# A change to a kernel

A Trainium2 kernel in raw Bass. Each change is traced through the code before it is run; then its result is given, and at the end why.

## The inputs

From the reference program:

~~~python
D_MODEL = 1024
BATCH = 1
SEQ = 256
DEPTH = 2
DEC_BATCH = 8
DEC_SEQ = 4
PAST_LEN = 1024
PAGE_SIZE = 128
N_EVEN = (DEPTH + 1) // 2
N_ODD = DEPTH // 2
D_FF = 2816
EPS = 1e-6
H_A = 8
DH_A = 64
H_IDX = 16
D_IDX = 64
TOPK_MAX = 256
IDX_Q_BLOCK = 64
H_B = 8
DH_B = 64
R_DECAY = 64
R_AAA = 64
R_GATE = 128
D_B_IN = 3 * H_B * DH_B + R_DECAY + R_AAA + R_GATE
LNX_EPS = 64e-5
H_C = 4
DK_C = 64
DV_C = 128
ROPE_BASE = 10000.0
H_D = 4
DK_D = 64
DV_D = 128
CONV_W = 4
CHUNK = 64
D_AB_IN = 3 * H_A * DH_A + H_IDX * D_IDX + D_IDX + H_IDX + D_B_IN
D_AB_OUT = H_A * DH_A + H_B * DH_B
D_CD_IN = 2 * H_C * DK_C + 2 * H_C * DV_C + 2 * H_D * DK_D + 2 * H_D * DV_D + 2 * H_D
D_CD_OUT = H_C * DV_C + H_D * DV_D
kernel_name = 'hybrid_dsa_rwkv7_retnet_mlstm_step'
F32 = jnp.float32
~~~

The reference program's inputs, by name, type and shape:

~~~text
x_prompt: float32 [1, 256, 1024]
x_sample: float32 [8, 4, 1024]
cache_k: float32 [1, 80, 128, 8, 64]
cache_v: float32 [1, 80, 128, 8, 64]
cache_kidx: float32 [1, 80, 128, 64]
state_rwkv: float32 [1, 8, 8, 64, 64]
state_shift: float32 [1, 8, 1792]
state_ret: float32 [1, 8, 4, 64, 128]
state_mlstm_C: float32 [1, 8, 4, 128, 64]
state_mlstm_n: float32 [1, 8, 4, 64]
state_mlstm_m: float32 [1, 8, 4]
state_conv: float32 [1, 8, 3, 512]
page_table: int32 [8, 8]
norm_g: float32 [2, 6, 1024]
ffn_wg: float32 [2, 2, 1024, 2816]
ffn_wu: float32 [2, 2, 1024, 2816]
ffn_wd: float32 [2, 2, 2816, 1024]
ab_w_in: float32 [1, 1024, 4432]
ab_w_out: float32 [1, 1024, 1024]
kidx_g: float32 [1, 64]
rwkv_mu: float32 [1, 1792]
rwkv_w0: float32 [1, 512]
rwkv_w2: float32 [1, 64, 512]
rwkv_a0: float32 [1, 512]
rwkv_a2: float32 [1, 64, 512]
rwkv_g2: float32 [1, 128, 512]
rwkv_kk: float32 [1, 512]
rwkv_ka: float32 [1, 512]
rwkv_rk: float32 [1, 8, 64]
rwkv_lnx_g: float32 [1, 512]
rwkv_lnx_b: float32 [1, 512]
cd_w_in: float32 [1, 1024, 3080]
cd_w_out: float32 [1, 1024, 1024]
ret_gn: float32 [1, 4, 128]
conv_w: float32 [1, 4, 512]
conv_b: float32 [1, 512]
mlstm_if_b: float32 [1, 2, 4]
mlstm_gn: float32 [1, 4, 128]
~~~

## The kernel

This version passes the check below. Parts that the changes do not touch are left out, as marked.

~~~python
from collections import namedtuple
from contextlib import ExitStack
import numpy as np
import concourse.bass as bass
from concourse import mybir
F32 = mybir.dt.float32
I32 = mybir.dt.int32
ALU = mybir.AluOpType
ACT = mybir.ActivationFunctionType
AX_X = mybir.AxisListType.X
P = 128
D_MODEL, D_FF = 1024, 2816
KT = D_MODEL // P
FT = D_FF // P
TP = 256
NB, TS = 8, 4
NS = NB * TS
NT = TP + NS
# ... lines 19 to 25 left out
class Chip:
    def __init__(self, nc, ctx, ins, outs):
# ... lines 28 to 38 left out
        size = RING * 2 * KT * P * 4
# ... lines 40 to 46 left out
        self.ident = sb("ident", [P, P])
        self.ones = sb("ones", [P, P])
        self.half_ones = sb("half_ones", [P, P])
# ... lines 50 to 71 left out
        psum = ctx.enter_context(nc.psum_tensor("psum", [P, 8, BANK], F32))
        self.banks = [psum[:, i] for i in range(8)]
        self.two_banks = [psum[:, 2 * b:2 * b + 2] for b in range(3)]
    def place(self, name, shape, dt, ctx):
        offset, size = self.top, 4 * int(np.prod(shape[1:]))
# ... lines 77 to 189 left out
class Pre:
# ... lines 191 to 196 left out
    def act_high(self, act, n):
        c = self.c
        act.activation(c.xhi[:, n], c.x[:, n], ACT.Copy, scale=c.gains[:, self.gain, n:n + 1]).then_inc(c.xhi_made, 1)
# ... lines 200 to 226 left out
    def pe(self, pe, bank):
        c = self.c
        pe.wait_ge(c.sq_added, 3 * (self.nth + 1))
        pe.matmul(bank[:, 0:NT], c.ones[:, :], self.sqsum[:, :], start=True, stop=True).then_inc(c.pre_sum, 1)
QT = NT // 4
TILES = ((0, 1), (1, 2), (2, 4), (4, 6), (6, 8))
class Tail:
# ... lines 234 to 277 left out
    def dve(self, dve):
        c = self.c
        dve.wait_ge(c.post_sd, self.done + 1)
        dve.reciprocal(self.rpost[:, :], self.sd[:, :]).then_inc(c.post_inverse, 1)
# ... lines 282 to 372 left out
def ffn_stage(c, f, pre, next_gain, prefetch):
# ... lines 374 to 444 left out
    def scalar(act):
# ... lines 446 to 451 left out
        for n in range(KT):
# ... lines 453 to 456 left out
            act.activation(yg[:, n], c.banks[4 + n % 2][:, 0:NT], ACT.Copy, scale=c.gains[:, gain, n:n + 1]).then_inc(y_done, 1)
        tail.act(act, c.banks[6])
    def vector(dve):
        def scale(u, i=0):
# ... lines 461 to 530 left out
def project_pe(c, pe, z_done, npairs, first, pre):
    def one(u, i=0):
# ... lines 533 to 537 left out
        for half in range(2):
# ... lines 539 to 574 left out
def project_values(c, pe, pair, tile_done, tiles=(0, 1, 2), ks=range(KT)):
    pe.wait_ge(c.pair_split, pair + 2)
    for i in tiles:
        t0, n = TOK[i]
        for k in ks:
            cols = slice(t0, t0 + n)
# ... lines 581 to 585 left out
TOK = ((0, P), (P, P), (TP, NS))
def token_rstd_pe(c, pe, rt_sum):
    for i, (t0, n) in enumerate(TOK):
        mm = pe.matmul(c.banks[7][0:n, i:i + 1], c.rstd[0:1, t0:t0 + n], c.ones[0:1, 0:1], start=True, stop=True)
    mm.then_inc(rt_sum, 1)
CH = 5
L = 64
# ... lines 593 to 600 left out
def recurrence(c, z, ymix, ymix_lo, idx, A, par, zlast, shared, pages, small, out):
    nc = c.nc
    S = {}
# ... lines 604 to 608 left out
        S[n] = c.stage_sem(n + "_rk")
# ... lines 610 to 645 left out
    B = c.banks
# ... lines 647 to 649 left out
    def half(q):
        return slice(q * 64, q * 64 + 64)
# ... lines 652 to 668 left out
    def restricted_keys(pool):
        pool.wait_ge(S["x_out"], N_POWERS)
        for h in range(HP):
            pool.tensor_tensor(BKb[:, h], BKt[:, 4, h].rearrange("p (a n) -> p a n", a=1).to_broadcast([P, NB, P]),
                               bmask.rearrange("p (b a) -> p b a", a=1).to_broadcast([P, NB, P]), ALU.mult).then_inc(S["ub_done"], 1)
# ... lines 674 to 678 left out
    def mixing(pool):
# ... lines 680 to 683 left out
        def step(out_, in0, in1, op):
# ... lines 685 to 732 left out
    def inputs(dve, ln):
# ... lines 734 to 751 left out
        def scaled(slot_of, a):
            for q in range(2):
                for c0, c1, n in ((0, 4, L), (4, 5, NS)):
                    cols = slice(c0 * L, c0 * L + (c1 - c0) * n)
# ... lines 756 to 764 left out
        dve.reciprocal(rows8, rows8).then_inc(S["inverse_done"], 1)
# ... lines 766 to 775 left out
    def chunks(dve, ln):
# ... lines 777 to 857 left out
        for h in range(HP):
            dve.wait_ge(S["mean_sum"], h + 1)
            dve.scalar_tensor_tensor(e2[:, h], B[h][:, 0:NT], -1.0 / 64, yT[:, h], ALU.mult, ALU.add).then_inc(S["yc_done"], 1)
        sample_state(0)
        dve.wait_ge(S["yc_done"], HP)
# ... lines 863 to 867 left out
        dve.reciprocal(rows8, rows8).then_inc(S["inverse_done"], 1)
# ... lines 869 to 893 left out
    def decays(act):
# ... lines 895 to 897 left out
        act.activation(e3, e3, ACT.Exp).then_inc(S["w_done"], 1)
        act.activation(e1, e2, ACT.Exp).then_inc(S["w_done"], 1)
        act.wait_ge(S["w_done"], 2)
        act.activation(e2, e2, ACT.Exp, scale=-1.0).then_inc(S["w_done"], 1)
        act.wait_ge(S["kk_max"], 2)
        act.activation(rows8, rows8, ACT.Sqrt).then_inc(S["root_done"], 1)
    def chunks_out(act):
        for h in range(HP):
            act.wait_ge(S["lora_sum"], 2 * HP + h + 1)
            act.activation(Gt[:, h], free[h][:, 0:NT], ACT.Copy).then_inc(S["lora_out"], 1)
# ... lines 908 to 915 left out
        for c_ in range(CH):
            act.wait_ge(S["act_grp"], CH + c_ + 1)
            act.activation(BKt[:, c_], B[1 + (CH + c_) % 3][:, :].rearrange("p (h l) -> p h l", h=HP), ACT.Copy).then_inc(S["act_out"], 1)
        for c_ in range(CH):
            act.wait_ge(S["dve_grp"], 16 + c_)
            act.activation(AKV[:, c_], B[4 + (15 + c_) % 2][:, 0:256].rearrange("p (h n) -> p h n", h=HP), ACT.Copy).then_inc(S["act_out"], 1)
        n = 0
        for it in range(1, 6):
            src, dst = (it - 1) % 2, it % 2
            for g, (m0, m1) in enumerate(GROUPS[it > 1]):
# ... lines 926 to 928 left out
                act.activation(PW[dst][:, m0:m1], B[g][:, 0:w].rearrange("p (m n) -> p m n", n=L), ACT.Copy).then_inc(S["pw_out"], 1)
                if it < 5:
                    act.wait_ge(S["pwt_sum"], n)
                    act.activation(PWT[dst][:, m0:m1], B[3 + g][:, 0:w].rearrange("p (m n) -> p m n", n=L), ACT.Copy).then_inc(S["pwt_out"], 1)
        for h in range(HP):
            act.activation(e3[:, h], Gt[:, h], ACT.Copy, scale=lng[:, h:h + 1]).then_inc(S["lora_out"], 1)
        act.wait_ge(S["i0_sum"], 1)
        act.activation(I0[:, :, :, :], B[5][:, 0:256].rearrange("p (h a t) -> p h a t", h=HP, a=2), ACT.Copy).then_inc(S["i0_out"], 1)
# ... lines 937 to 941 left out
        def outputs(c_, n, bank):
            act.wait_ge(S["y_sum"], n)
            w = L if c_ < 4 else NS
            act.activation(yT[:, :, c_ * L:c_ * L + w], B[bank][:, 0:HP * w].rearrange("p (h t) -> p h t", h=HP), ACT.Copy).then_inc(S["y_out"], 1)
# ... lines 946 to 959 left out
        for h in range(HP):
            act.wait_ge(S["yc_done"], h + 1)
            act.activation(f2[:, h], e2[:, h], ACT.Square).then_inc(S["yc_sq"], 1)
        act.wait_ge(S["i0_sum"], 2)
        act.activation(rows8, B[6][0:8, 0:NT], ACT.Sqrt, scale=1.0 / 64, bias=c.eps[0:8, 3:4]).then_inc(S["root_done"], 1)
# ... lines 965 to 991 left out
    def value_products(pe):
# ... lines 993 to 999 left out
        for c_ in range(CH):
# ... lines 1001 to 1003 left out
            for q in range(2):
                lo = (1 - q) * 64
                for h in range(HP):
                    mm = pe.matmul(B[1 + c_ % 3][lo:lo + n, h * L:h * L + L], v[:, h, c_ * L:c_ * L + n],
                                   c.ident[:, half(q)], start=True, stop=True)
            mm.then_inc(S["act_grp"], 1)
    def chunk_products(pe):
        pe.wait_ge(S["bk_done"], 1)
        for c_ in range(CH):
            pe.wait_ge(S["act_out"], CH + c_ - 2)
            for h in range(HP):
                mm = pe.transpose(B[1 + (CH + c_) % 3][:, h * P:h * P + P], BK[:, h, c_].rearrange("p a l -> p (a l)"), c.ident[:, :])
# ... lines 1016 to 1050 left out
        for it in range(1, 6):
# ... lines 1052 to 1057 left out
            for g, (m0, m1) in enumerate(groups):
# ... lines 1059 to 1074 left out
            for g, (m0, m1) in enumerate(groups):
# ... lines 1076 to 1089 left out
        for h in range(HP):
            pe.matmul(B[h][:, 0:NT], c.half_ones[:, :], e2[:, h], start=True, stop=True).then_inc(S["kk_sum"], 1)
# ... lines 1092 to 1100 left out
        both = [(h, q) for h in range(HP) for q in range(2)]
# ... lines 1102 to 1118 left out
        def inner(c_, bank, n=L):
# ... lines 1120 to 1135 left out
        for h, q in both:
            mm = pe.matmul(B[4][q * 64:q * 64 + NS, h * L:h * L + L], I0[half(q), h, 0], c.ident[half(q), half(q)], start=True, stop=True)
# ... lines 1138 to 1155 left out
        for h, q in both:
            mm = pe.matmul(B[7][half(q), h * NS:h * NS + NS], c.ident[half(q), half(q)], I0[half(q), h, 1], start=False, stop=True, skip_group_check=True)
# ... lines 1158 to 1166 left out
        for h in range(HP):
            pe.matmul(B[h][:, 0:NT], c.half_ones[:, :], yT[:, h], start=True, stop=True).then_inc(S["mean_sum"], 1)
# ... lines 1169 to 1180 left out
        pe.wait_ge(S["yc_done"], HP)
# ... lines 1182 to 1228 left out
def dsa_stage(c, z, vtok, ymix, ymix_lo, idx, pre, joined):
# ... lines 1230 to 1235 left out
    S = {n: c.stage_sem(n + "_ds") for n in (
        "ki_sq", "ki_sum", "ki_sd", "ki_done", "wi_done", "qi_done", "qz_zero", "qz_done",
        "ip_sum", "ip_rel", "ip_acc", "is_sum", "is_rel", "is_used", "is_out",
        "tp_max", "tp_rep", "mp_done", "q_moved", "ts_max", "ts_rep", "ms_done",
        "sp_sum", "ri_done", "nb_done", "sp_exp", "pn_done", "pt_sum", "pt_out", "op_sum", "op_out",
        "ks_sum", "ks_out", "mb_sum", "mb_done", "ss_nb", "ss_exp", "ss_norm", "st_sum", "st_out", "pv_sum", "pv_out", "kv_used")}
    kv_landed = [c.stage_sem(f"kv_landed{i}") for i in range(6)]
    S["par_loaded"] = idx.par_loaded
    with ExitStack() as ctx:
# ... lines 1245 to 1296 left out
        B = c.banks
        q, k, qz_src, ki = z[:, 0:4], z[:, 4:8], z[:, 8:16], z[:, 30]
        def half(u):
            return slice(u * 64, u * 64 + 64)
        def quarter(s):
            return slice(s * NS, s * NS + NS)
# ... lines 1303 to 1368 left out
        def tensor(pe):
# ... lines 1370 to 1385 left out
            pe.matmul(B[0][:, 0:NT], c.half_ones[:, :], kisq[:, :], start=True, stop=True).then_inc(S["ki_sum"], 1)
            pe.wait_ge(S["par_loaded"], 112)
            for t in range(2):
                pe.matmul(B[1][:, t * 16:t * 16 + 16], z[0:16, 31, t * P:t * P + P], c.ident[0:16, 0:16], start=True, stop=True)
# ... lines 1390 to 1431 left out
            def probs_out(h):
# ... lines 1433 to 1435 left out
                for kt in range(2):
                    for t in range(2):
                        mm = pe.transpose(B[2 + h % 2][:, kt * TP + t * P:kt * TP + t * P + P], pa[:, h % 2, t, kt * P:kt * P + P], c.ident[:, :])
# ... lines 1439 to 1449 left out
            def key_scores(g):
# ... lines 1451 to 1458 left out
                for ch, (c0, w) in enumerate(CHUNKS):
# ... lines 1460 to 1467 left out
            for h in range(8):
# ... lines 1469 to 1475 left out
                for t in range(2):
                    mm = pe.matmul(out[t], c.ident[:, :], mp[:, t], start=False, stop=True, skip_group_check=True)
# ... lines 1478 to 1497 left out
            def weights_transposed(g):
                pe.wait_ge(S["ss_norm"], g + 1)
                for m in range(3):
# ... lines 1501 to 1503 left out
                    for j in range(4 * m, min(4 * m + 4, 9)):
                        w = P if j < 8 else NS
                        mm = pe.transpose(B[m][0:w, (j - 4 * m) * P:(j - 4 * m + 1) * P], sc[:, g, j * P:j * P + w], c.ident[:, :])
                    mm.then_inc(S["st_sum"], 1)
            def heads_transposed(g):
                pe.wait_ge(S["pv_out"], g + 1)
                for h in range(HP):
                    mm = pe.transpose(B[6 * g][:, h * P:h * P + P], pa_flat[:, g, h * P:h * P + P], c.ident[:, :])
                mm.then_inc(S["pv_sum"], 1)
            def sample_values(seqs, js):
                g = seqs[0] // 4
                for j in js:
                    for b in seqs:
                        cols = slice(32 * (b % 4), 32 * (b % 4) + 32)
                        if j < NPG:
                            mm = pe.matmul(B[5 + g][cols, :], pts[:, g, j, cols], page_of(VALUE_SLOTS[b], j), start=(j == 0), stop=False)
                        else:
                            mm = pe.matmul(B[5 + g][cols, :], pts[0:NS, g, 8, cols], vtok[0:NS, 2, :], start=False, stop=True)
# ... lines 1522 to 1546 left out
        def pt_out(act, h):
# ... lines 1548 to 1550 left out
            act.activation(pt[:, h % 2], B[2 + h % 2][:, :].rearrange("p (k n) -> p k n", k=2), ACT.Copy).then_inc(S["pt_out"], 1)
        def scalar(act):
# ... lines 1553 to 1561 left out
            def value_rows(i):
                n = TOK[i][1]
# ... lines 1564 to 1567 left out
                act.activation(vtok[0:n, i], B[4 + i][0:n, :], ACT.Copy, scale=rt[0:n, i:i + 1]).then_inc(v_done, 1)
# ... lines 1569 to 1571 left out
            for i, (t0, n) in enumerate(TOK):
                act.activation(rt[0:n, i:i + 1], B[7][0:n, i:i + 1], ACT.Copy).then_inc(rt_ready, 1)
            act.wait_ge(rt_ready, 3)
            act.wait_ge(S["ki_sum"], 1)
            act.activation(kisd[:, :], B[0][:, 0:NT], ACT.Sqrt, scale=1.0 / 64, bias=c.eps[:, 0:1]).then_inc(S["ki_sd"], 1)
# ... lines 1577 to 1592 left out
            def keys_out(g):
                for ch, (c0, w) in enumerate(CHUNKS):
                    act.wait_ge(S["ks_sum"], 4 * g + 4)
                    act.activation(sc[:, g, c0:c0 + w], B[5 + ch][:, 0:w], ACT.Copy).then_inc(S["ks_out"], 1)
            def norm(h):
                act.wait_ge(S["ri_done"], h + 1)
                for t in range(2):
                    ins = act.activation(pa[:, h % 2, t], pa[:, h % 2, t], ACT.Copy, scale=ri[:, h % 2, t:t + 1])
                ins.then_inc(S["pn_done"], 1)
            for h in range(8):
# ... lines 1603 to 1605 left out
                for t in range(2):
                    ins = act.activation(pa[:, h % 2, t], B[h % 2][:, t * TP:(t + 1) * TP], ACT.Exp, scale=SCALE_A, bias=nb_[:, h % 2, t:t + 1],
# ... lines 1608 to 1617 left out
            for g in range(2):
                act.wait_ge(S["ss_nb"], g + 1)
                act.activation(sc[:, g], sc[:, g], ACT.Exp, scale=SCALE_A, bias=nbs[:, g:g + 1], accum_out=rss[:, g:g + 1]).then_inc(S["ss_exp"], 1)
            def weights_out(g):
                for m in range(3):
                    act.wait_ge(S["st_sum"], 3 * g + m + 1)
                    if m < 2:
                        act.activation(pts[:, g, 4 * m:4 * m + 4], B[m][:, :].rearrange("p (j r) -> p j r", j=4), ACT.Copy).then_inc(S["st_out"], 1)
                    else:
                        act.activation(pts[0:NS, g, 8], B[m][0:NS, 0:P], ACT.Copy).then_inc(S["st_out"], 1)
            def values_out(g):
                act.wait_ge(S["kv_used"], NB + 2 * g + 3)
                act.activation(pa_flat[:, g], B[5 + g][:, :], ACT.Copy).then_inc(S["pv_out"], 1)
# ... lines 1631 to 1637 left out
        def vector(dve):
            def ln(ins):
                c.link(dve, "dve", ins)
# ... lines 1641 to 1643 left out
            ln(dve.reciprocal(kisd[:, :], kisd[:, :]))
# ... lines 1645 to 1647 left out
            dve.tensor_tensor(wsel[:, :, :], wmask[:, :, :], B[1][:, 32:64].rearrange("p (a n) -> p a n", a=1).to_broadcast([P, 4, NS]),
# ... lines 1649 to 1693 left out
            def norm(h):
                bf = h % 2
                dve.wait_ge(S["sp_exp"], h + 1)
                dve.reciprocal(ri[:, bf], rs[:, bf]).then_inc(S["ri_done"], 1)
# ... lines 1698 to 1740 left out
            def select():
                dve.tensor_scalar(n_equal[:, :], n_above[:, :], -1.0, float(KS), ALU.mult, ALU.add)
                ln(dve.tensor_tensor_scan(rank[:, :], c.ones[0:NS, 0:1].to_broadcast([NS, KEYS]), iss[:, :], 0.0, ALU.mult, ALU.add))
# ... lines 1744 to 1766 left out
            def masked(g):
                for ch, (c0, w) in enumerate(CHUNKS):
# ... lines 1769 to 1776 left out
            def divided(g):
                dve.wait_ge(S["ss_exp"], g + 1)
                ln(dve.reciprocal(ris[:, g:g + 1], rss[:, g:g + 1]))
# ... lines 1780 to 1797 left out
ST_COLS = 384
EXT = 3 + TP
class CdParams:
    def __init__(self, c, ctx):
# ... lines 1802 to 1816 left out
        self.sel = sb("sel", [P, 4, P])
# ... lines 1818 to 1826 left out
def cd_stage(c, z, vtok, ymix, ymix_lo, params, pre, out):
# ... lines 1828 to 1834 left out
    S = {n: c.sem(n + "_cm") for n in (
        "n_loaded", "rs_loaded", "c_loaded", "rot_sum", "rope_done", "qdec_done", "ext_pad", "conv_out", "conv_done", "silu_done",
        "gate_x", "gate_ln", "gate_arg", "gate_exp", "s_sum", "s_out", "kt_sum", "kt_out", "y_sum", "y_out", "rp_sum", "rp_out",
        "vb_done", "rn_sum", "rn_out", "gut_sum", "m_sum", "e_arg", "e_exp", "qk_sum", "a_done", "emj_sum", "emj_out", "sq_sum", "qsc_done",
        "wt_sum", "c_kept", "kd_sum", "kd_out", "num_sum", "h_done", "cp_sum", "cp_out", "kb_done", "cn_sum", "cn_out", "n_sum", "n_out",
        "mean_sum", "yc_done", "yc_sq", "var_sum", "var_sd", "var_rows", "var_all", "var_used", "gates_done", "padded")}
    with ExitStack() as ctx:
# ... lines 1842 to 1846 left out
        head_cols, head_rows, sel, selq, rows, m0, bm, convT = p_.head_cols, p_.head_rows, p_.sel, p_.selq, p_.rows, p_.m0, p_.bm, p_.convT
        gn, tap, g4 = par[:, 0:8], par[:, 8:28].rearrange("p (a i) -> p a i", i=5), par[:, 28:30]
        spare = c.ring[:, :].rearrange("p s a k m -> p (s a k m)")
        c0 = c.in_pair_hi("c0_cm", [P, NB, 4, 64], 0)[:, :, :, :]
        rs0 = spare[:, 4096:6144].rearrange("p (b h e) -> p b h e", b=NB, h=2)
        c0t = spare[:, 6144:8192].rearrange("p (b h e) -> p b h e", b=NB, h=2)
        ext = ymix[:, :].rearrange("p k t -> p (k t)")[:, 8 * NT - 4 * 315:8 * NT].rearrange("p (a n) -> p a n", a=4)
        spare2 = c.down[:, :].rearrange("p s k m -> p (s k m)")
        scT = spare2[:, 0:8 * ST_COLS].rearrange("p (h n) -> p h n", h=8)
        E = spare2[:, 8 * ST_COLS:12 * ST_COLS].rearrange("p (h n) -> p h n", h=4)
# ... lines 1857 to 1863 stand in the diff
        clast = sb("clast", [P, 4, 3 * (1 + NB)])
        g_rows = sb("g", [P, 9, NT])
        g, gem_rows = g_rows[0:4], g_rows[:, 7]
        gx, gn_, ge, gb, gu, gM, gsc, gem, gws = (g[:, j] for j in range(9))
        negM_rows = sb("negM", [P, NT])
        negM = negM_rows[0:4]
        sd_rows = (negM_rows[:, :], gem_rows)
        car, mnew = sb("car", [4, NB]), sb("mnew", [4, 1 + NB])
        scs = sb("scs", [NS, 8, NS])
        Es = sb("Es", [NS, 4, NS])
# ... lines 1874 to 1880 stand in the diff
        KB_rows = VB_rows[:, :].rearrange("p a b e -> p (a b e)").rearrange("p (h b d) -> p h b d", h=4, b=NB)
        VB, KB = VB_rows[0:NS], KB_rows[0:NS]
        hN = c.xscratch
        yc, ysq = c.xscratch2, z[:, 0:8]
        rsp = spare2[:, 4608:4864].rearrange("p (h e) -> p h e", h=2)
        csp = spare2[:, 4864:5120].rearrange("p (h d) -> p h d", h=4)
        nsp = spare2[0:1, 5120:5376]
        B = c.banks
        vc, vd = vtok[:, 0:3], vtok[:, 3:6]
        Q, K, GC, OG = z[:, 0:2], z[:, 2:4], z[:, 4:8], z[:, 12:16]
        def half(u):
            return slice(u * 64, u * 64 + 64)
# ... lines 1893 to 1896 left out
        def sync(sp):
# ... lines 1898 to 1912 left out
            sp.dma_start(c0t, c.ins["c0t"]).then_inc(S["c_loaded"], 16)
# ... lines 1914 to 1925 left out
            sp.wait_ge(S["num_sum"], 4)
# ... lines 1927 to 1936 left out
        def gpsimd(pool):
            pool.wait_ge(z_done, 1)
            for i, pad in enumerate((negM_rows[:, :], gem_rows, kw[:, 2], vd[NS:64, 2], vd[64:P, 2])):
# ... lines 1940 to 1946 left out
        def vector(dve):
            def ln(ins):
                c.link(dve, "dve", ins)
            def take(u):
                dve.wait_ge(c.pair_done, first + u + 1)
                dve.tensor_tensor(z[:, 2 * u:2 * u + 2], c.two_banks[bank_pair(u, 0 if u < RING else 1)][:, :, 0:NT],
                                  c.rstd[:, :].rearrange("p (a t) -> p a t", a=1).to_broadcast([P, 2, NT]), ALU.mult).then_inc(z_done, 1)
# ... lines 1954 to 1982 left out
            for i in range(4):
                dve.wait_ge(S["rot_sum"], i + 1)
                dve.tensor_tensor(tmp[:, 0], z[:, i], cs[:, 0], ALU.mult)
                ln(dve.tensor_tensor(tmp[:, 1], B[i][:, 0:NT], cs[:, 1], ALU.mult))
                dve.tensor_tensor(z[:, i], tmp[:, 0], tmp[:, 1], ALU.add).then_inc(S["rope_done"], 1)
# ... lines 1988 to 1999 left out
            dve.tensor_tensor(seqs(gsc), m0[:, 1:].rearrange("p (b a) -> p b a", a=1).to_broadcast([4, NB, TS]), seqs(gM), ALU.subtract)
            ln(dve.tensor_tensor(gem, gb, gM, ALU.add))
            dve.tensor_scalar(gws[:, 0:TP], gu[:, 0:TP], gM[:, TP - 1:TP], None, ALU.subtract)
            dve.tensor_tensor(seqs(gws), seqs(gu), gM[:, SEQ::TS].rearrange("p (b a) -> p b a", a=1).to_broadcast([4, NB, TS]), ALU.subtract)
            dve.tensor_tensor(car[:, :], m0[:, 1:], gM[:, SEQ::TS], ALU.subtract)
            dve.tensor_copy(mnew[:, 0:1], gem[:, TP - 1:TP])
            dve.tensor_copy(mnew[:, 1:], gem[:, SEQ::TS]).then_inc(S["gate_arg"], 1)
# ... lines 2007 to 2017 left out
            for h in range(4):
                dve.wait_ge(S["s_sum"], h + 1)
                dve.tensor_tensor(scT[:, h, 0:TP], B[h][:, 0:TP], dmask[:, h], ALU.mult)
                dve.tensor_tensor(scT[:, h, TP:ST_COLS], B[h][:, TP:ST_COLS], dmask[:, h, 0:P], ALU.mult)
                dve.tensor_tensor(scs[:, h], B[h][0:NS, ST_COLS:ST_COLS + NS], dms[:, h], ALU.mult).then_inc(S["s_out"], 1)
            for i in range(4):
                for a in range(4):
                    for dst, src in ((cacc[:, a, 0:TP], ext[:, a, 3 - i:3 - i + TP]), (seqs(cacc[:, a]), es[:, a, :, 3 - i:7 - i])):
# ... lines 2026 to 2032 left out
            def ret_values(hp):
                if hp:
                    dve.wait_ge(S["rn_sum"], 1)
                for p_ in range(2):
                    h = 2 * hp + p_
                    last = dve.tensor_tensor(VB[:, p_], vc[0:NS, 2, h * P:h * P + P].rearrange("p (a e) -> p a e", a=1).to_broadcast([NS, NB, P]),
                                             bm[:, :].rearrange("p (b a) -> p b a", a=1).to_broadcast([NS, NB, P]), ALU.mult)
# ... lines 2040 to 2045 left out
            for i, (t0, n) in enumerate(TOK):
                last = dve.tensor_tensor(kw[0:n, i].rearrange("p (h d) -> p h d", h=4),
                                         B[4 + i // 2][0:n, (i % 2) * 256:(i % 2) * 256 + 256].rearrange("p (h d) -> p h d", h=4),
                                         wS[0:n, i].rearrange("p (h a) -> p h a", a=1).to_broadcast([n, 4, 64]), ALU.mult)
# ... lines 2050 to 2053 left out
            for h in range(4):
# ... lines 2055 to 2057 left out
                dve.scalar_tensor_tensor(E[:, h, TP:ST_COLS], bk[:, P:TP], guT[:, 1, h:h + 1], lmask[:, 0:P], ALU.add, ALU.min)
# ... lines 2059 to 2064 left out
            def weigh_scores(h):
# ... lines 2066 to 2068 left out
                dve.scalar_tensor_tensor(scT[:, 4 + h], bk[:, 0:ST_COLS], 0.125, E[:, h], ALU.mult, ALU.mult)
                dve.scalar_tensor_tensor(scs[:, 4 + h], bk[0:NS, ST_COLS:ST_COLS + NS], 0.125, Es[:, h], ALU.mult, ALU.mult).then_inc(S["a_done"], 1)
# ... lines 2071 to 2074 left out
            for h in range(4):
                dve.wait_ge(S["mean_sum"], h + 1)
                dve.scalar_tensor_tensor(yc[:, h], B[h][:, 0:NT], -1.0 / P, hN[:, h], ALU.mult, ALU.add).then_inc(S["yc_done"], 1)
# ... lines 2078 to 2080 left out
            dve.wait_ge(S["sq_sum"], 1)
            ln(dve.tensor_tensor(qsc[:, :, :], qk[:, 0:2, TP:NT], B[6][:, 0:2 * NS].rearrange("p (h n) -> p h n", h=2), ALU.mult))
            dve.wait_ge(S["n_loaded"], 32)
            for hp in range(2):
                last = dve.tensor_tensor(seqs_(qn[:, hp]), seqs_(qsc[:, hp]), n0t[:, :, hp:hp + 1].to_broadcast([P, NB, TS]), ALU.mult)
            last.then_inc(S["qsc_done"], 1)
            dve.wait_ge(S["wt_sum"], 1)
            dve.tensor_copy(carp[:, :, :], B[7][:, 16:16 + 4 * NB].rearrange("p (h b) -> p h b", h=4))
# ... lines 2089 to 2094 stand in the diff
            def normalised(h, bank):
                dve.wait_ge(S["var_all"], h + 1)
                dve.scalar_tensor_tensor(yc[:, h], yc[:, h], gn[:, h:h + 1], B[bank][:, 0:NT], ALU.mult, ALU.mult).then_inc(S["var_used"], 1)
                dve.wait_ge(S["var_used"], h + 1)
                if h % 4 == 0:
                    dve.wait_ge(S["gates_done"], h + 4)
                dve.tensor_tensor(ymix[:, h], yc[:, h], ymix[:, h], ALU.mult).then_inc(ymix_made, 1)
            def low_part(h):
# ... lines 2103 to 2106 left out
            for i, (t0, n) in enumerate(TOK):
                last = dve.tensor_tensor(kws[0:n, i].rearrange("p (h d) -> p h d", h=4),
                                         B[4 + i // 2][0:n, (i % 2) * 256:(i % 2) * 256 + 256].rearrange("p (h d) -> p h d", h=4),
                                         wt[0:n, i].rearrange("p (h a) -> p h a", a=1).to_broadcast([n, 4, 64]), ALU.mult)
            last.then_inc(S["kd_out"], 1)
            dve.wait_ge(S["n_loaded"], 32)
            ln(dve.tensor_tensor(n0[:, :].rearrange("p (h d) -> p h d", h=4), n0[:, :].rearrange("p (h d) -> p h d", h=4),
                                 carb[:, :].rearrange("p (h a) -> p h a", a=1).to_broadcast([NB, 4, 64]), ALU.mult))
            for h in range(4):
                normalised(h, 6 + h % 2)
                if h:
# ... lines 2118 to 2129 stand in the diff
            for h, bank in zip(range(4, 8), (0, 1, 4, 5)):
                dve.wait_ge(S["mean_sum"], h + 1)
                dve.scalar_tensor_tensor(yc[:, h], B[bank][:, 0:NT], -1.0 / P, hN[:, h], ALU.mult, ALU.add).then_inc(S["yc_done"], 1)
            low_part(3)
            dve.wait_ge(c.pair_masked, first + OUT + 2)
            s1 = (first + OUT + 1) % RING
            low_bits(dve, c.ring_lo[:, s1], c.ring[:, s1], c.whi[:, s1]).then_inc(c.pair_split, 1)
# ... lines 2137 to 2149 left out
        def scalar(act):
            def value_rows(w, i):
                n = TOK[i][1]
# ... lines 2153 to 2156 left out
                act.activation(vtok[0:n, 3 * w + i], B[4 + i][0:n, :], ACT.Copy, scale=rt[0:n, i:i + 1]).then_inc(v_done, 1)
# ... lines 2158 to 2161 left out
            for i, (t0, n) in enumerate(TOK):
                act.activation(rt[0:n, i:i + 1], B[7][0:n, i:i + 1], ACT.Copy).then_inc(rt_ready, 1)
            act.wait_ge(rt_ready, 3)
            act.wait_ge(S["gate_x"], 1)
            c.link(act, "act", act.activation(ge, ge, ACT.Exp))
            act.activation(ge, ge, ACT.Ln, bias=c.ones[0:4, 0:1]).then_inc(S["gate_ln"], 1)
# ... lines 2168 to 2170 left out
            act.activation(gsc[:, TP:NT], gsc[:, TP:NT], ACT.Exp)
            act.activation(gws, gws, ACT.Exp)
            act.activation(car[:, :], car[:, :], ACT.Exp).then_inc(S["gate_exp"], 1)
            for i in range(3):
                value_rows(1, i)
            for h in range(4):
                act.wait_ge(S["y_sum"], h + 1)
                act.activation(hN[:, h], B[h][:, 0:NT], ACT.Copy).then_inc(S["y_out"], 1)
            act.wait_ge(S["conv_done"], 1)
            for a in range(4):
                act.activation(qk[:, a], cacc[:, a], ACT.Silu).then_inc(S["silu_done"], 1)
            for h in range(4):
                act.activation(ymix[:, h], GC[:, h], ACT.Silu).then_inc(S["gates_done"], 1)
            for h in range(4):
                act.wait_ge(S["e_arg"], h + 1)
                act.activation(E[:, h], E[:, h], ACT.Exp)
                act.activation(Es[:, h], Es[:, h], ACT.Exp).then_inc(S["e_exp"], 1)
            act.wait_ge(S["rp_sum"], 1)
            act.activation(rsp[:, :, :], B[4][:, 0:256].rearrange("p (h e) -> p h e", h=2), ACT.Copy).then_inc(S["rp_out"], 1)
            for h in range(4):
                act.wait_ge(S["yc_done"], h + 1)
                act.activation(ysq[:, h], yc[:, h], ACT.Square).then_inc(S["yc_sq"], 1)
# ... lines 2193 to 2204 stand in the diff
                act.activation(KB[:, :, b], kws[0:NS, 2].rearrange("p (h d) -> p h d", h=4), ACT.Copy, scale=bm[:, b:b + 1]).then_inc(S["kb_done"], 1)
            def high_part(h):
                act.wait_ge(ymix_made, h + 1)
# ... lines 2208 to 2213 stand in the diff
                for b in range(NB):
                    act.activation(c0[:, b, h], c0[:, b, h], ACT.Copy, scale=carp[:, h, b:b + 1]).then_inc(S["c_kept"], 1)
            s1 = (first + OUT + 1) % RING
            act.wait_ge(c.ring_landed[s1], 16 * ((first + OUT + 1) // RING + 1))
            act.wait_ge(c.pair_masked, first + OUT + 1)
            act_mask(act, c.whi[:, s1], c.ring[:, s1]).then_inc(c.pair_masked, 1)
            act.wait_ge(S["cp_sum"], 1)
            act.activation(csp[:, :, :], B[2][:, 0:256].rearrange("p (h d) -> p h d", h=4), ACT.Copy).then_inc(S["cp_out"], 1)
            for h in range(4, 8):
                act.wait_ge(S["yc_done"], h + 1)
# ... lines 2224 to 2227 left out
            act.activation(nsp[:, :], B[3][0:1, 256:512], ACT.Copy).then_inc(S["n_out"], 1)
            for h in range(4, 8):
                high_part(h)
        def tensor(pe):
            sg_ = dict(skip_group_check=True)
            BLOCKS = ((0, TP, 0, P), (TP, P, P, P), (ST_COLS, NS, TP, NS))
# ... lines 2234 to 2261 left out
            for hp in range(2):
                pe.wait_ge(S["s_out"], 2 * hp + 2)
                two = (2 * hp, 2 * hp + 1)
                v_ = {h: vc[:, :, h * P:h * P + P] for h in two}
                for h in two:
                    pe.matmul(B[h][:, 0:TP], v_[h][:, 0], scT[:, h, 0:TP], start=True, stop=False, **sg_)
                    pe.matmul(B[h][:, P:TP], v_[h][:, 1], scT[:, h, TP:ST_COLS], start=False, stop=True, **sg_)
                for h in two:
                    pe.matmul(B[h][:, TP:NT], v_[h][0:NS, 2], scs[:, h], start=False, stop=False, **sg_)
                for b in range(NB):
                    o = TP + b * TS
                    for h in two:
                        mm = pe.matmul(B[h][:, o:o + TS], rs0[half(h % 2), b, hp], qdec[half(h % 2), hp, b * TS:b * TS + TS], start=False, stop=True, **sg_)
                mm.then_inc(S["y_sum"], 2)
            pe.wait_ge(S["gate_arg"], 1)
            for i, (t0, n) in enumerate(TOK):
                mm = pe.matmul(B[7][0:n, 4 * i:4 * i + 4], gu[:, t0:t0 + n], c.ident[0:4, 0:4], start=True, stop=True)
            mm.then_inc(S["gut_sum"], 1)
            pe.wait_ge(v_done, 5)
            for i, (t0, n) in enumerate(TOK):
                for hp in range(2):
                    o = (i % 2) * 256 + hp * P
                    mm = pe.transpose(B[4 + i // 2][0:n, o:o + P], K[:, hp, t0:t0 + n], c.ident[:, :])
            mm.then_inc(S["kt_sum"], 1)
            pe.wait_ge(v_done, 6)
            for h in range(4):
                if h >= 1:
                    pe.wait_ge(S["e_arg"], max(h - 1, 1))
                pe.matmul(B[6 + h % 2][:, 0:NT], sel[:, h], negM_rows[:, :], start=True, stop=True).then_inc(S["m_sum"], 1)
            pe.wait_ge(S["kt_out"], 1)
            for h in range(4):
                hf, hp = half(h % 2), h // 2
                for i in range(2):
                    mm = pe.matmul(B[4][hf, hp * P:hp * P + P], kw[:, i, h * 64:h * 64 + 64], vc[:, i, h * P:h * P + P], start=(i == 0), stop=(i == 1))
# ... lines 2296 to 2307 left out
            def query_keys(hp):
                if hp:
                    pe.wait_ge(S["a_done"], 2)
# ... lines 2311 to 2319 left out
            for h in range(4):
                pe.wait_ge(S["y_out"], h + 1)
                pe.matmul(B[h][:, 0:NT], c.ones[:, :], hN[:, h], start=True, stop=True).then_inc(S["mean_sum"], 1)
# ... lines 2323 to 2329 left out
            for i, (t0, n) in enumerate(TOK):
                mm = pe.matmul(B[7][0:n, 4 * i:4 * i + 4], gws[:, t0:t0 + n], c.ident[0:4, 0:4], start=True, stop=True)
            for h in range(4):
                mm = pe.matmul(B[7][:, 16 + h * NB:16 + h * NB + NB], sel[0:4, h], car[:, :], start=True, stop=True)
            mm = pe.matmul(B[7][0:NB, 64:68], car[:, :], c.ident[0:4, 0:4], start=True, stop=True)
            mm.then_inc(S["wt_sum"], 1)
            def squares(hs, out):
                for h in hs:
                    pe.wait_ge(S["yc_sq"], h + 1)
                    mm = pe.matmul(out, head_cols[:, h], ysq[:, h], start=(h == hs[0]), stop=(h == hs[-1]), **sg_)
                mm.then_inc(S["var_sum"], 1)
            def spread(h, bank):
# ... lines 2342 to 2352 stand in the diff
                    mm = pe.transpose(B[4 + i // 2][0:n, o:o + P], qk[:, 2 + hp, t0:t0 + n], c.ident[:, :])
            mm.then_inc(S["kd_sum"], 1)
            spread(0, 6)
# ... lines 2356 to 2386 stand in the diff
            def sample_state(h, bank):
                pe.matmul(B[bank][:, :], vd[:, 2, h * P:h * P + P], KB_rows[:, h].rearrange("p b d -> p (b d)"), start=True, stop=True).then_inc(S["cn_sum"], 1)
            pe.wait_ge(S["padded"], 5)
            pe.wait_ge(S["h_done"], 2)
            mean(4, 0)
            mean(5, 1)
            for h in range(4):
                for i in range(2):
                    mm = pe.matmul(B[2][:, h * 64:h * 64 + 64], vd[:, i, h * P:h * P + P], kws[:, i, h * 64:h * 64 + 64], start=(i == 0), stop=(i == 1))
# ... lines 2396 to 2398 left out
            for i in range(2):
                mm = pe.matmul(B[3][0:1, 256:512], c.ones[:, 0:1], kws[:, i], start=(i == 0), stop=(i == 1))
# ... lines 2401 to 2440 left out
        mm = three_products(pe, c.banks[self.banks[n]][:, 0:NT], c.whi[:, s, n % 2, k], c.ring_lo[:, s, n % 2, k], c.xhi[:, k], self.ymix_lo[:, k],
                            k == 0, k == KT - 1)
        if k == KT - 1:
            mm.then_inc(*((c.pair_done, 1) if n % 2 else (self.out_sum, 1)))
def out_stage(c, name, ymix, ymix_lo, gain, next_gain, prefetch, sent=0, joined=None):
# ... lines 2446 to 2478 left out
    def scalar(act):
# ... lines 2480 to 2483 left out
        for n in range(KT):
# ... lines 2485 to 2491 left out
            act.activation(yg[:, n], c.banks[out_banks[n]][:, 0:NT], ACT.Copy, scale=c.gains[:, gain, n:n + 1]).then_inc(y_done, 1)
# ... lines 2493 to 2569 left out
def lay_out_rwkv(m, i):
# ... lines 2571 to 2573 left out
    cols = np.concatenate([q, k, qi, zb, ki, ki, wi, np.zeros((D_MODEL, 112), np.float32)], 1)
    wv = v.reshape(KT, P, 2048 // 4).transpose(1, 0, 2).reshape(P, 2, 2048).transpose(1, 0, 2)
    m["w_ab"] = np.concatenate([pairs(columns(cols)), wv])
# ... lines 2577 to 2583 left out
    seg = np.ones(NT, np.float32)
# ... lines 2585 to 2588 left out
    same = (s_ < NS) & (t < NS) & (s_ // TS == t // TS)
    g = [np.concatenate([(s_ < t) & x, (s_ <= t) & x], 1) for x in (np.ones((L, L), bool), same)]
# ... lines 2591 to 2606 left out
    row = np.arange(P)
    b2, par, hp, tt = row // 64, row // 32 % 2, row // 4 % 8, row % 4
# ... lines 2609 to 2612 left out
def lay_out_cd(m, i):
    w = i["cd_w_in"][0]
    qc, kc, vc, gc, qkd, vd, ig, fg, og = np.split(w, np.cumsum([256, 256, 512, 512, 512, 512, 4, 4]), axis=1)
# ... lines 2616 to 2618 left out
    m["w_cd"] = np.concatenate([pairs(columns(np.concatenate([qc, kc, gc, qkd, og], 1))), values(vc), values(vd)])
# ... lines 2620 to 2642 left out
    last = np.concatenate([TP - 1 - np.arange(TP), np.tile(TS - 1 - np.arange(TS), P // TS)]).reshape(3, P).T
# ... lines 2644 to 2648 left out
    m["sel"] = np.tile(np.eye(P, 4, dtype=np.float32)[:, :, None], (1, 1, P))
    m["selq"] = (hrow[:, None, None] == (2 * np.arange(2)[:, None] + par[None])[None]).astype(np.float32)
    seg = np.ones(NT, np.float32)
# ... lines 2652 to 2662 left out
    m["c0t"] = np.ascontiguousarray(C.reshape(NB, 2, 2, P, 64).transpose(2, 4, 0, 1, 3).reshape(P, NB, 2, P))
def lay_out(i):
# ... lines 2665 to 2668 left out
    m["ident"] = np.eye(P, dtype=np.float32)
    m["ones"] = np.ones((P, P), np.float32)
    m["half_ones"] = np.kron(np.eye(2, dtype=np.float32), np.ones((64, 64), np.float32))
# ... lines 2672 to 2719 left out
~~~

## The check

Each version is built for the chip and then run in the instruction-level simulator with its race detector on. The run must end, and the outputs must be finite and agree with the reference within bounds. A version can fail by a data race, a semaphore race, a deadlock, NaN or inf, wrong values, a read of memory that it has not written, or a refusal by the build. The simulator fills memory that was never written with NaN and refuses most reads of bytes that still belong to an earlier tile.

## Change 1, to the kernel above

~~~diff
--- before.py
+++ after.py
@@ -1857,7 +1857,8 @@
         n0 = spare2[0:NB, 5376:5632]
         n0t = sb("n0t", [P, NB, 2])
         tmp = sb("tmp", [P, 2, NT])
-        hd, hr = tmp[:, 0], tmp[:, 1]
+        floor_t, size_t, share_t = (tmp[:, 0, 12 * j:12 * j + 12] for j in range(3))
+        both_sizes = ((P, slice(0, 8)), (NS, slice(8, 12)))
         qdec, qsc, qn = sb("qdec", [P, 2, NS]), sb("qsc", [P, 2, NS]), sb("qn", [P, 2, NS])
         cacc = sb("cacc", [P, 4, NT])
         qk = sb("qk", [P, 4, NT])
@@ -1874,7 +1875,6 @@
         kw, kws = sb("kw", [P, 3, 256]), sb("kws", [P, 3, 256])
         wt = sb("wt", [P, 3, 4])
         guT = sb("guT", [P, 3, 4])
-        emj = cacc
         carp = sb("carp", [P, 4, NB])
         carb = sb("carb", [NB, 4])
         VB_rows = c.in_pair_hi("VB_cm", [P, 2, NB, P], 3)
@@ -2089,6 +2089,20 @@
             dve.tensor_copy(carb[:, :], B[7][0:NB, 64:68]).then_inc(wt_made, 1)
             ln(dve.tensor_scalar(wt[:, 0:2], B[7][:, 0:8].rearrange("p (i h) -> p i h", i=2), 0.125, None, ALU.mult))
             ln(dve.tensor_scalar(wt[0:NS, 2], B[7][0:NS, 8:12], 0.125, None, ALU.mult))
+            dve.wait_ge(S["emj_sum"], 2)
+            dve.wait_ge(S["emj_out"], 1)
+            for step in range(3):
+                for n, cols in both_sizes:
+                    den, size = B[1][0:n, cols], size_t[0:n, cols]
+                    if step == 0:
+                        last = dve.scalar_tensor_tensor(size, den, -1.0, floor_t[0:n, cols], ALU.mult, ALU.max)
+                    elif step == 1:
+                        last = dve.tensor_tensor(size, den, size, ALU.max)
+                    else:
+                        last = dve.reciprocal(share_t[0:n, cols], size)
+                if step < 2:
+                    ln(last)
+            last.then_inc(S["emj_out"], 1)
             def reciprocal_rows(i):
                 dve.wait_ge(S["var_sd"], i + 1)
                 dve.reciprocal(sd_rows[i][0:8], sd_rows[i][0:8]).then_inc(S["var_rows"], 1)
@@ -2118,12 +2132,8 @@
                     low_part(h - 1)
             for h in range(4):
                 dve.wait_ge(S["num_sum"], h + 1)
-                dve.wait_ge(S["emj_out"], 4)
-                num, den = B[2 * h][:, 0:NT], B[2 * h + 1][:, 0:NT]
-                ln(dve.scalar_tensor_tensor(hd[:, :], den, -1.0, emj[:, h], ALU.mult, ALU.max))
-                ln(dve.tensor_tensor(hd[:, :], den, hd[:, :], ALU.max))
-                ln(dve.reciprocal(hr[:, :], hd[:, :]))
-                dve.tensor_tensor(hN[:, 4 + h], num, hr[:, :], ALU.mult).then_inc(S["h_done"], 1)
+                dve.wait_ge(S["emj_out"], 3 + h)
+                dve.tensor_tensor(hN[:, 4 + h], B[2 * h][:, 0:NT], cacc[:, h], ALU.mult).then_inc(S["h_done"], 1)
             def sample_state(h, bank):
                 dve.wait_ge(S["cn_sum"], h + 1)
                 dve.tensor_tensor(c0[:, :, h], c0[:, :, h], B[bank][:, :].rearrange("p (b d) -> p b d", b=NB), ALU.add).then_inc(S["cn_out"], 1)
@@ -2193,12 +2203,18 @@
             def deviation(i, bank):
                 act.wait_ge(S["var_sum"], i + 1)
                 act.activation(sd_rows[i][0:8], B[bank][0:8, 0:NT], ACT.Sqrt, scale=1.0 / P, bias=c.eps[0:8, 2:3]).then_inc(S["var_sd"], 1)
+            act.wait_ge(S["emj_sum"], 1)
+            for n, cols in both_sizes:
+                last = act.activation(floor_t[0:n, cols], B[0][0:n, cols], ACT.Exp, scale=-1.0)
+            last.then_inc(S["emj_out"], 1)
             deviation(0, 6)
-            for h in range(4):
-                act.wait_ge(S["emj_sum"], h + 1)
-                act.activation(emj[:, h], B[h][:, 0:NT], ACT.Exp, scale=-1.0).then_inc(S["emj_out"], 1)
+            def shares(*heads):
+                for h in heads:
+                    act.wait_ge(S["emj_sum"], 3 + h)
+                    act.activation(cacc[:, h], B[2 * h + 1][:, 0:NT], ACT.Copy).then_inc(S["emj_out"], 1)
             for h in range(4):
                 act.activation(ymix[:, 4 + h], OG[:, h], ACT.Sigmoid).then_inc(S["gates_done"], 1)
+            shares(0, 1)
             act.wait_ge(S["kd_out"], 1)
             act.wait_ge(S["rn_sum"], 2)
             for b in range(NB):
@@ -2208,6 +2224,7 @@
                 act_mask(act, c.xhi[:, h], ymix[:, h]).then_inc(ymix_high, 1)
             for h in range(4):
                 high_part(h)
+            shares(2, 3)
             act.wait_ge(wt_made, 1)
             act.wait_ge(S["c_loaded"], 32)
             for h in range(4):
@@ -2342,11 +2359,20 @@
                 pe.wait_ge(S["var_rows"], h // 4 + 1)
                 pe.matmul(B[bank][:, 0:NT], head_rows[:, h], sd_rows[h // 4], start=True, stop=True).then_inc(S["var_all"], 1)
             pe.wait_ge(S["qsc_done"], 1)
+            pe.wait_ge(S["yc_done"], 4)
+            for i, (t0, n) in enumerate(TOK):
+                mm = pe.matmul(B[0][0:n, 4 * i:4 * i + 4], gem[:, t0:t0 + n], c.ident[0:4, 0:4], start=True, stop=True)
+            mm.then_inc(S["emj_sum"], 1)
             squares(range(4), B[6][0:8, 0:NT])
+            pe.wait_ge(S["a_done"], 4)
             for h in range(4):
-                pe.wait_ge(S["yc_done"], h + 1)
-                pe.matmul(B[h][:, 0:NT], sel[:, h], gem_rows, start=True, stop=True).then_inc(S["emj_sum"], 1)
-            pe.wait_ge(S["a_done"], 4)
+                hf, one = half(h % 2), c.ones[:, 0:1]
+                pe.matmul(B[1][:, h:h + 1], scT[:, 4 + h, 0:P], one, start=True, stop=True)
+                pe.matmul(B[1][:, 4 + h:5 + h], scT[:, 4 + h, P:TP], one, start=True, stop=False)
+                pe.matmul(B[1][:, 4 + h:5 + h], scT[:, 4 + h, TP:ST_COLS], one, start=False, stop=True)
+                pe.matmul(B[1][0:NS, 8 + h:9 + h], scs[:, 4 + h], c.ones[0:NS, 0:1], start=True, stop=False)
+                mm = pe.matmul(B[1][0:NS, 8 + h:9 + h], qn[hf, h // 2], c.ones[hf, 0:1], start=False, stop=True)
+            mm.then_inc(S["emj_sum"], 1)
             for i, (t0, n) in enumerate(TOK):
                 for hp in range(2):
                     o = (i % 2) * 256 + hp * P
@@ -2356,31 +2382,34 @@
             spread(1, 7)
             pe.wait_ge(S["qsc_done"], 1)
             pe.wait_ge(S["c_loaded"], 32)
-            pe.wait_ge(S["emj_out"], 4)
+            pe.wait_ge(S["emj_out"], 1)
             for hp in range(2):
                 two = (2 * hp, 2 * hp + 1)
                 if hp:
                     pe.wait_ge(S["kd_out"], 1)
                     pe.wait_ge(S["var_used"], 4)
-                sides = []
                 for h in two:
                     v_ = vd[:, :, h * P:h * P + P]
-                    sides += [(h, 2 * h, v_[:, 0], v_[:, 1], v_[0:NS, 2]), (h, 2 * h + 1, c.ones[:, :], c.ones[:, :], c.ones[0:NS, :])]
-                for h, bn, l0, l1, l2 in sides:
-                    pe.matmul(B[bn][:, 0:TP], l0, scT[:, 4 + h, 0:TP], start=True, stop=False, **sg_)
-                    pe.matmul(B[bn][:, P:TP], l1, scT[:, 4 + h, TP:ST_COLS], start=False, stop=True, **sg_)
+                    pe.matmul(B[2 * h][:, 0:TP], v_[:, 0], scT[:, 4 + h, 0:TP], start=True, stop=False, **sg_)
+                    pe.matmul(B[2 * h][:, P:TP], v_[:, 1], scT[:, 4 + h, TP:ST_COLS], start=False, stop=True, **sg_)
                 if hp == 0:
                     for h in (2, 3):
                         pe.wait_ge(S["var_used"], h - 1)
                         spread(h, 6 + h % 2)
-                for h, bn, l0, l1, l2 in sides:
-                    pe.matmul(B[bn][:, TP:NT], l2, scs[:, 4 + h], start=False, stop=False, **sg_)
+                    pe.wait_ge(S["emj_out"], 2)
+                for h in two:
+                    for i, (t0, n) in enumerate(TOK):
+                        mm = pe.matmul(B[2 * h + 1][:, t0:t0 + n], share_t[0:n, 4 * i + h:4 * i + h + 1].to_broadcast([n, P]), c.ident[0:n, 0:n],
+                                  start=True, stop=True, **sg_)
+                    mm.then_inc(S["emj_sum"], 1)
+                for h in two:
+                    pe.matmul(B[2 * h][:, TP:NT], vd[0:NS, 2, h * P:h * P + P], scs[:, 4 + h], start=False, stop=False, **sg_)
                 for b in range(NB):
                     o = TP + b * TS
                     for h in two:
-                        pe.matmul(B[2 * h][:, o:o + TS], c0t[half(h % 2), b, hp], qsc[half(h % 2), hp, b * TS:b * TS + TS], start=False, stop=True, **sg_)
-                for h in two:
-                    pe.matmul(B[2 * h + 1][:, TP:NT], c.ones[half(h % 2), :], qn[half(h % 2), hp], start=False, stop=True, **sg_).then_inc(S["num_sum"], 1)
+                        mm = pe.matmul(B[2 * h][:, o:o + TS], c0t[half(h % 2), b, hp], qsc[half(h % 2), hp, b * TS:b * TS + TS], start=False, stop=True, **sg_)
+                        if b == NB - 1:
+                            mm.then_inc(S["num_sum"], 1)
             def mean(h, bank):
                 pe.wait_ge(S["h_done"], h - 3)
                 pe.matmul(B[bank][:, 0:NT], c.ones[:, :], hN[:, h], start=True, stop=True).then_inc(S["mean_sum"], 1)
~~~

### Trace

1. Hunks in order.
   - H1: `hd, hr` go. `floor_t, size_t, share_t` become three 12-column slices of `tmp[:, 0]`, and `both_sizes` is added.
   - H2: the alias `emj = cacc` goes.
   - H3 (DVE): waits on `emj_sum` 2 and `emj_out` 1, then three small steps on B[1] and `tmp`, then `emj_out` +1.
   - H4 (DVE): the head loop becomes one multiply, B[2h] by `cacc[:, h]`, behind `emj_out` 3+h.
   - H5 (ACT): one Exp of B[0] in two pieces, plus `shares`, which copies B[2h+1] to `cacc`.
   - H6 (ACT): `shares(2, 3)` after the `high_part` loop.
   - H7 (PE): `gem` is transposed into B[0]; denominators go as columns into B[1].
   - H8 (PE): denominator rows are dropped, shares are spread into B[2h+1], and `num_sum` moves to the b=7 matmul.

2. Values, prompt tokens. Does the column form give the old denominator? The old code summed `scT[:, 4+h, 0:TP]` over keys into 0:TP and `TP:ST_COLS` into P:TP. The new code puts the `0:P` sum in column h. Column 4+h gets `P:TP` (start) plus `TP:ST_COLS` (accumulate). Queries 128..255 therefore receive both key blocks. Equal.

3. Values, samples. Column 8+h on 32 partitions gets `scs[:, 4 + h]` summed over keys, plus `qn[hf, h // 2]` summed over 64 rows. The old version used the same two terms with `c.ones` as weights. For h=3, hf is 64:128 and h//2 is 1; both operands start at partition 64. Equal.

4. Do the many `start=True` matmuls in B[1] destroy sums? The Trainium skill's PSUM page says a first matmul clears bits, not data, over the bank and written quadrants. Each two-part group finishes before the next start: h=0 runs column 0, then 4 and 4, then 8 and 8, then h=1 column 1. No group is open when another starts, so finished columns keep their data.

5. Layout of B[0]: `gem[:, t0:t0 + n]` is [4, n] against a 4x4 identity, giving [n, 4] at 4i. Columns 0:8 hold 128 rows and 8:12 hold 32 rows. `both_sizes` reads exactly those, so no unwritten PSUM is read. `gem` was written before `gate_arg`, on which PE waited earlier. `sd_rows[1]` overlays it only at `deviation(1)`, which waits for a second `var_sum`, issued later on PE. Closed.

6. Arithmetic on DVE: size = max(-den, exp(-m)), then max(den, size), then reciprocal. Each of steps 0 and 1 reads B[1] plus one SBUF tensor, a single PSUM tensor input starting at partition 0. `ln(last)` links only the second of each pair; is the first piece covered? The VectorE queue is strict FIFO, so the later one's completion covers the earlier. The next step cannot begin before the link. The reciprocal carries `emj_out` +1 behind every B[1] read.

7. Spreading: lhsT is a [n,1] column broadcast to [n, 128], rhs is the n x n identity, output [128, n] at t0. Each output column m is share[m] on all partitions. For i=2, n=32, columns 8+h are read on 32 rows only, as written. Is a zero step legal for the stationary operand? It is an element step along the partition, with dim 0 stepping one row, which fits the SBUF page's operand form. The Trainium skill does not state a ban or permission specific to LDWEIGHTS. A small risk stays.

8. `emj_sum` counts: PE gives 1 (B[0]), 2 (B[1]), then 3, 4 at hp=0 and 5, 6 at hp=1. ACT waits 1, then 3+h, i.e. 3, 4, 5, 6. DVE waits 2. All increments come from PE in order.

9. `emj_out` counts: ACT 1, DVE 2, ACT 3..6. Can two engines' increments swap? DVE waits for 1 before its own. ACT's third needs `emj_sum` 3, issued after PE's `wait_ge(S["emj_out"], 2)`. The order is fixed, so no wait can be met by the wrong increment.

10. Deadlock at the first shares. ACT stops in `shares(0, 1)` before `high_part`. PE reaches the h=0 spread only after `spread(2)` and `spread(3)`, needing `var_used` 1 and 2. DVE runs normalised(0), then normalised(1), and only afterwards `low_part(0)`, which may need ACT's high part. Normalised(0) needs `gates_done` 4, given by the earlier Silu loop. `var_rows` needs `deviation(0)`, before `shares` on ACT. `kd_out` needs only PE transposes already issued. So `var_used` 2 arrives, PE posts 3 and 4, and ACT continues.

11. Deadlock at the second shares. PE at hp=1 waits `kd_out` 1 and `var_used` 4. Normalised(3) comes after `low_part(1)`, needing at most high parts 0 and 1, and ACT issues all four `high_part` calls before `shares(2, 3)`. High_part(3) waits `ymix_made` 4, given by normalised(3) itself. PE then posts 5 and 6. No cycle.

12. Deadlock in the denominator stage. DVE waits `emj_sum` 2; PE needs `yc_done` 4, `yc_sq` 4 and `a_done` 4. The `yc_done` increments stand before DVE's block, and the squares stand before ACT's floor Exp. The `weigh_scores` calls are partly left out, but no call is printed between `wt_sum` and the new block. The later kd work on DVE depends on the old `a_done` 4 wait, so nothing shown places them after it.

13. Bank reuse. B[0] and B[1] are written after `yc_done` 4, so mean readers are done. Numerators rewrite B[0] after `emj_out` 1, i.e. after ACT's read. Shares rewrite B[1] after `emj_out` 2, after DVE's reads. B[5] and B[7] at hp=1 sit behind `kd_out` and `var_used` 4. `mean(5, 1)` rewrites B[1] after `h_done` 2; DVE's first head waited `emj_out` 3, so ACT's copy is finished. ACT, DVE and PE meet in different banks meanwhile.

14. Numerator group: start on B[2h][0:TP] clears the bank's bits, P:TP accumulates, and TP:NT overwrites then accumulates. The intervening starts hit B[6], B[7], B[1], B[3] for hp=0 and B[5], B[7] for hp=1, never B[2h]. `num_sum` on the b=7 matmul follows every write of that head, since matmuls complete in program order. Count 4 at `sync` still covers all c0t, scT and qsc reads.

15. SBUF reuse. `tmp` was last read visibly by rope on DVE, ahead of the `yc_done` increments that gate ACT's first write. Nothing visible rewrites it before the hp=1 shares. `cacc` was read by Silu on ACT itself, and PE waits on `silu_done` 4 before the `emj_sum` increments that gate ACT's copies. DVE reads `cacc[:, h]` only at `emj_out` 3+h.

16. Row tiles: `scs` (rows 0:32) then `qn` (rows 64:128 for odd h) write one column of B[1]. The PSUM page warns that different row tiles writing one bank can collide. On the chip this is a real hazard, and at one column it could be a silent wrong sum. The old lines had the same pair, `l2` with K=32 and then `qn[half(h % 2), hp]` into B[2h+1], under the same simulator. It is not a new kind of access.

17. Weighing: no fault was found in values, counts or ordering. The riskiest new access is the PE rewrite of B[1] with shares, closed by `pe.wait_ge(S["emj_out"], 2)`. Residual doubt lies in the broadcast stationary operand and the left-out lines. The forecast is a pass.

Verdict before the run: it passes the check (chance of passing: 85 in 100).

### Result

The version failed with a data race.

~~~text
PsumBankConflict: PSUM bank conflict (core 0): PE WRITE(psum) and the earlier PE WRITE(psum) both use PSUM bank 1, partitions 0-31, and nothing orders them: the earlier instruction is PE instruction #7966 and engine PE is only synchronized with PE instructions through #7946. PSUM collision: two Tensor Engine matmuls from different row tiles (stationary operands at SBUF partitions 0 and 64, tiling mode 64x32) write the same PSUM bank quadrant (partitions 0-31 and 0-31) without ordering. The PE array runs different row tiles of one tiling mode concurrently; on trn2 this is NRT error 1004 (PSUM_COLLISION) at 4 or more fp32 columns per matmul and silently wrong sums at 1-2 columns.
Prior Instruction I-10335 :  PE Matmult out=[dt.float32@psum_set+520:[[4096, 32], [1, 1]]] in=[dt.float32@ones_57_set:[[128, 64], [1, 1]], dt.float32@qn_cm_6774_set:[[64, 64], [1, 32]]] start_tensor_calc=False stop_tensor_calc=True tile_size=(64, 32) tile_position=(0, 0) 
Current Instruction I-10340 :  PE Matmult out=[dt.float32@psum_set+521:[[4096, 32], [1, 1]]] in=[dt.float32@ones_57_set+8192:[[128, 64], [1, 1]], dt.float32@qn_cm_6774_set+4096:[[64, 64], [1, 32]]] start_tensor_calc=False stop_tensor_calc=True tile_size=(64, 32) tile_position=(64, 0) 
~~~

## Trying a fix

The message names two TensorE writes into bank 1, partitions 0-31: I-10335 at psum+520 and I-10340 at psum+521, which are columns 8 and 9 of `B[1]`. Both come from `mm = pe.matmul(B[1][0:NS, 8 + h:9 + h], qn[hf, h // 2], ...)`, for h=0 with rows at partition 0 and for h=1 with rows at 64, both in tiling mode 64x32. That line set off the fault. The old code wrote each head's `qn` product into its own bank, `B[2 * h + 1]`. PE's last synchronisation reaches only #7946, before #7966. The same slip recurs between heads 1 and 2 and heads 2 and 3. Step 16 compared only `scs` with `qn` inside one head. A repair must keep all four products on one row tile. `c.half_ones` columns 0 and 64 select the halves, so a 128-row product gives the same sums without waits.

~~~diff
--- before.py
+++ after.py
@@ -2367,10 +2367,10 @@
             pe.wait_ge(S["a_done"], 4)
             for h in range(4):
-                hf, one = half(h % 2), c.ones[:, 0:1]
+                side, one = 64 * (h % 2), c.ones[:, 0:1]
                 pe.matmul(B[1][:, h:h + 1], scT[:, 4 + h, 0:P], one, start=True, stop=True)
                 pe.matmul(B[1][:, 4 + h:5 + h], scT[:, 4 + h, P:TP], one, start=True, stop=False)
                 pe.matmul(B[1][:, 4 + h:5 + h], scT[:, 4 + h, TP:ST_COLS], one, start=False, stop=True)
                 pe.matmul(B[1][0:NS, 8 + h:9 + h], scs[:, 4 + h], c.ones[0:NS, 0:1], start=True, stop=False)
-                mm = pe.matmul(B[1][0:NS, 8 + h:9 + h], qn[hf, h // 2], c.ones[hf, 0:1], start=False, stop=True)
+                mm = pe.matmul(B[1][0:NS, 8 + h:9 + h], qn[:, h // 2], c.half_ones[:, side:side + 1], start=False, stop=True)
             mm.then_inc(S["emj_sum"], 1)
             for i, (t0, n) in enumerate(TOK):
~~~

Every `qn` product now spans all 128 rows, so no pair of them sits on different row tiles. `qn[:, hp]` is written on all partitions before `qsc_done`, and the zeros of `half_ones` drop the other head's rows. No count or space total moves. The risks are a left-out line that reuses `half_ones`, and a later fault hidden so far, such as the broadcast stationary operand or a reuse of `tmp`. Both look small, so a pass is expected. Chance of passing: 85 in 100.

The patched version passed the check.

The run confirms that 128-row `qn` products pass, and with them the broadcast stationary operand and the counts in simulation; the patched version was not run on a chip. The patch cures the fault, adds no wait and gives up no part of the change. "A repair must keep all four products on one row tile" is too strong: a semaphore wait between different row tiles, or separate banks for odd and even heads, would also keep the rule.

## Why change 1 failed

The deciding rule comes from the message and from the Trainium skill's PSUM page: TensorE writes from different row tiles of one tiling mode into one bank and quadrant must be ordered. Different columns do not help. Queue order alone does not supply the order.

Whether a chip would be harmed here is not shown: each output is one column, where the PSUM page measured silently wrong sums without an error for different row tiles of one tiling mode, but matmuls of other row counts stand between these two.

The trace in hindsight. Step 16 failed. It came to the right rule and bank but tested `scs` against `qn` within one head. Those contract 32 and 64 rows, whereas the rule concerns row tiles of one tiling mode. The pair that mattered was `qn` of one head against `qn` of the next.

It then closed with "The old lines had the same pair", which passed over the output banks: the removed line put h=0 in bank 1 and h=1 in bank 3. Listing `hf` and the output bank for h=0 and h=1 would have shown this before the run.

Step 13 checked bank reuse between phases and engines, not between the PE matmuls of the block. Step 6 overstated its ground: the Trainium skill's Vector engine page says the DRAIN does not make a same-engine read-after-write safe, so the links are what counts there. No run blamed those lines, and the patched version leaves them as they were.

To carry over. When matmul outputs from separate PSUM banks are gathered into one bank, list each matmul's contraction rows, start partition and output quadrant across all loop trips. Any two that write the same bank and quadrant with equal tiling mode but different row tiles need ordering, even in disjoint columns.
